# A change to a kernel

A Trainium2 kernel in Tile for eight cores. Each change is traced through the code before it is run; then its result is given, and at the end why.

## The inputs

From the reference program:

~~~python
D_MODEL = 2048
BATCH = 1
SEQ = 256
DEPTH = 2
N_A_LAYERS = DEPTH // 2
N_B_LAYERS = DEPTH - N_A_LAYERS
SSM_EXPAND = 2
D_INNER = SSM_EXPAND * D_MODEL
SSM_HEAD_DIM = 64
SSM_HEADS = D_INNER // SSM_HEAD_DIM
SSM_GROUPS = 8
SSM_HEADS_PER_GROUP = SSM_HEADS // SSM_GROUPS
SSM_STATE = 128
CONV_K = 4
SSD_CHUNK = 256
CONV_DIM = D_INNER + 2 * SSM_GROUPS * SSM_STATE
A_IN_DIM = D_INNER + CONV_DIM + SSM_HEADS
GNORM_GROUPS = SSM_GROUPS
ATT_HEADS = 16
ATT_HEAD_DIM = D_MODEL // ATT_HEADS
ATT_WIDTH = ATT_HEADS * ATT_HEAD_DIM
B_IN_DIM = 2 * ATT_WIDTH
KV_DIM = 2 * ATT_WIDTH
MOBA_BLOCK = 256
MOBA_TOPK = 3
Q_CHUNK = 32
ROPE_THETA = 10000.0
EPS = 1e-5
kernel_name = "yoco_mamba2_moba_hybrid"
_drawn_inputs = setup_float32
def setup_float32(seed: int = 0) -> dict:
    key = jax.random.key(0)
    ks = jax.random.split(key, 20)
    f32 = jnp.float32
    def nrm(k, shape, scale):
        return jax.random.normal(k, shape, f32) * scale
    def gain(k, shape):
        return 1.0 + 0.01 * jax.random.normal(k, shape, f32)
    dt = jnp.exp(jax.random.uniform(ks[5], (N_A_LAYERS, SSM_HEADS), f32)
                 * (math.log(0.1) - math.log(0.001)) + math.log(0.001))
    dt_bias = dt + jnp.log(-jnp.expm1(-dt))
    return {
        "x": jax.random.normal(ks[0], (BATCH, SEQ, D_MODEL), f32),
        "a_norm_g": gain(ks[1], (N_A_LAYERS, D_MODEL)),
        "a_w_in": nrm(ks[2], (N_A_LAYERS, D_MODEL, A_IN_DIM), D_MODEL ** -0.5),
        "a_conv_w": nrm(ks[3], (N_A_LAYERS, CONV_K, CONV_DIM), CONV_K ** -0.5),
        "a_conv_b": nrm(ks[4], (N_A_LAYERS, CONV_DIM), 0.01),
        "a_dt_bias": dt_bias,
        "a_A_log": jnp.log(jax.random.uniform(ks[6], (N_A_LAYERS, SSM_HEADS), f32, 1.0, 16.0)),
        "a_D": 1.0 + 0.1 * jax.random.normal(ks[7], (N_A_LAYERS, SSM_HEADS), f32),
        "a_gnorm_g": gain(ks[8], (N_A_LAYERS, D_INNER)),
        "a_w_out": nrm(ks[9], (N_A_LAYERS, D_INNER, D_MODEL), D_INNER ** -0.5),
        "kv_norm_g": gain(ks[10], (D_MODEL,)),
        "w_kv": nrm(ks[11], (D_MODEL, KV_DIM), D_MODEL ** -0.5),
        "b_norm_g": gain(ks[12], (N_B_LAYERS, D_MODEL)),
        "b_w_in": nrm(ks[13], (N_B_LAYERS, D_MODEL, B_IN_DIM), D_MODEL ** -0.5),
        "b_w_out": nrm(ks[14], (N_B_LAYERS, ATT_WIDTH, D_MODEL), ATT_WIDTH ** -0.5),
        "final_norm_g": gain(ks[15], (D_MODEL,)),
    }
def setup_float32(seed=0):
    import zlib
    import numpy as np
    out = dict(_drawn_inputs(seed))
    spreads = {}
    factors = {'a_norm_g': 5.022,
     'a_conv_b': 5.757,
     'a_gnorm_g': 7.993,
     'kv_norm_g': 8.0,
     'b_norm_g': 8.0,
     'final_norm_g': 166.176,
     'a_D': 12.813}
    for name, (base, spread) in spreads.items():
        noise = np.random.default_rng([zlib.crc32(name.encode()), seed]).standard_normal(out[name].shape)
        drawn = base * np.exp(spread * noise) if base else spread * noise
        out[name] = __import__('jax').numpy.asarray(drawn.astype(out[name].dtype))
    for name, factor in factors.items():
        out[name] = (out[name] * factor).astype(out[name].dtype)
    return out
def setup_inputs():
    return {k: jnp.asarray(v).astype(jnp.bfloat16) for k, v in setup_float32(0).items()}
~~~

## The kernel

This version passes the check below.

~~~python
from contextlib import ExitStack
import numpy as np
import ml_dtypes
import concourse.bass as bass
from concourse import mybir
BF = mybir.dt.bfloat16
F = mybir.dt.float32
H = mybir.dt.float16
AL = mybir.AluOpType
AF = mybir.ActivationFunctionType
AX = mybir.AxisListType
GROUPS = [list(range(8))]
EPS = 1e-5
def input_shard_spec():
    return {
        "a_w_out": (None, None, ("core_a", "core_b", "hbm")),
        "b_w_out": (None, None, ("core_a", "core_b", "hbm")),
        "final_norm_g": (("core_a", "core_b", "hbm"),),
        "a_gnorm_g": (None, ("core_a", "core_b", "hbm")),
        "a_D": (None, ("core_a", "core_b", "hbm")),
        "a_dt_bias": (None, ("core_a", "core_b", "hbm")),
        "a_A_log": (None, ("core_a", "core_b", "hbm")),
    }
def _consts():
    ident = np.eye(128, dtype=np.float32)
    t = np.arange(128)
    up = (t[:, None] <= t[None, :]).astype(np.float32)
    u01 = np.concatenate([up, np.ones((128, 128), np.float32)], axis=1)
    low = (t[:, None] > t[None, :]).astype(np.float32)
    inv = 10000.0 ** (-np.arange(0, 128, 2, dtype=np.float64) / 128)
    ang = np.arange(256, dtype=np.float64)[:, None] * inv[None, :]
    cos, sin = np.cos(ang), np.sin(ang)
    cosf = cos.reshape(2, 128, 64)
    sinf = np.concatenate([-sin, sin], axis=1).reshape(2, 128, 128)
    cb = np.concatenate([u01, low], axis=1)
    ch = np.concatenate([cosf[0], cosf[1], sinf[0], sinf[1]], axis=1)
    return ident.astype(ml_dtypes.bfloat16), cb.astype(ml_dtypes.bfloat16), ch.astype(np.float16)
def kernel(tc, ins, outs):
    nc = tc.nc
    out = outs[0]
    ib_np, cb_np, ch_np = _consts()
    c_ib = nc.inline_tensor(ib_np, name="c_ib")
    c_bf = nc.inline_tensor(cb_np, name="c_bf")
    c_h = nc.inline_tensor(ch_np, name="c_h")
    x = ins["x"][0]
    w_in = ins["a_w_in"][0]
    ET = mybir.EngineType
    with tc.sbuf_pool(name="sb", bufs=1) as sb, \
            tc.psum_pool(name="pb", bufs=4) as pb, tc.psum_pool(name="pt", bufs=2) as pt, \
            tc.psum_pool(name="pm", bufs=2) as pm, ExitStack() as es:
        esa = es.enter_context(ExitStack())
        sa = esa.enter_context(tc.sbuf_pool(name="sa", bufs=1))
        wk = esa.enter_context(tc.sbuf_pool(name="wka", bufs=2))
        def S(name, shape, dt=BF, tag=None):
            return sb.tile(shape, dt, name=name, tag=tag or name)
        def SA(name, shape, dt=BF):
            return sa.tile(shape, dt, name=name)
        xs_in = SA("x_tok", [128, 2, 2048])
        idb = S("idb", [128, 128])
        cbt = S("cbt", [128, 384])
        mneg = S("mneg", [128, 128])
        cht = S("cht", [128, 384], H)
        idh = S("idh", [128, 128], H)
        maskt = S("maskt", [128, 128], H)
        rowa = SA("rowa", [16, 128])
        rows = SA("rows", [5, 768])
        rowk = SA("rowk", [36, 128])
        wx = [S("wx%d" % i, [128, 4, 512], tag="w%d" % i) for i in range(4)]
        wz = [S("wzk%d" % i, [128, 4, 512], tag="wz%d" % i) for i in range(4)]
        wbc = [S("wbc%d" % b, [128, 16, 128], tag="bc%d" % b) for b in range(2)]
        wd = SA("wd", [128, 16, 8])
        wo = S("wo", [128, 32, 256])
        wq0 = [S("wq0%d" % i, [128, 8, 256]) for i in range(4)]
        xown = S("xown", [128, 2, 256])
        fg = S("fg", [128, 256])
        par = S("par", [128, 3, 8])
        Y = [S("Y%d" % i, [128, 8, 256], H) for i in range(4)]
        RG = [S("RG%d" % h, [128, 8, 1], F) for h in range(2)]
        X = [S("X0", [128, 2, 8, 128], H), S("X1", [128, 8, 256], H)]
        QX = [S("QX%d" % h, [128, 8, 256], H) for h in range(2)]
        SS = [S("SS%d" % h, [128, 8, 1], F) for h in range(2)]
        O = [S("O%d" % i, [128, 8, 128], H) for i in range(4)]
        FN = [S("FN%d" % i, [128, 2, 8, 65], F) for i in range(2)]
        cc = es.enter_context(tc.collective(replica_groups=GROUPS, sems=14,
                                            shared_outs=[t[:] for t in Y + RG + X + SS + O + FN]))
        es.enter_context(tc.manual_schedule(engines={ET.PE, ET.Activation, ET.DVE, ET.SP, ET.Pool}))
        semi = [0]
        pend = []
        def allgather(dst, src, more=False):
            if pend:
                s, inc, dsts = pend.pop()
            else:
                s, inc, dsts = cc.sems[semi[0]], 0, []
                semi[0] += 1
            inc += cc.remote_dma_broadcast_einops(dst, src, remote_sem=s, repeat="R p f -> S p R f")
            dsts = dsts + [dst]
            if more:
                pend.append((s, inc, dsts))
            else:
                cc.wait_inc(s, inc, acquire=dsts)
        XC = ((0, 512), (512, 1024), (1024, 1536), (1536, 2048))
        pidp = nc.gpsimd.partition_id()
        nc.scalar.dma_start(out=idb[:], in_=c_ib[:, :])
        nc.scalar.preload_act_table_set("natural_log_exp_and_others")
        for a, b in XC:
            nc.sync.dma_start(out=xs_in[:, :, a:b], in_=x[:, a:b].rearrange("(h p) c -> p h c", p=128))
            if a == 0:
                nc.sync.dma_start(out=rowa[:], in_=ins["a_norm_g"][0].rearrange("(k c) -> k c", c=128))
        pid = nc.sync.partition_id()
        dum = S("dum", [128, 512])
        nc.vector.memset(dum[:], 0.0)
        cw = ins["a_conv_w"][0]
        cbias = ins["a_conv_b"]
        nc.gpsimd.dma_start(out=rows[0:4, 512:768].rearrange("t (a c) -> t a c", a=2),
                            in_=cw[:, 4096:6144].rearrange("t (a g c) -> t a g c", a=2, g=8)[:, :, bass.ds(pidp, 1), :].rearrange("t a g c -> t a (g c)"))
        nc.gpsimd.dma_start(out=rows[4:5, 512:768].rearrange("t (a c) -> t a c", a=2),
                            in_=cbias[:, 4096:6144].rearrange("t (a g c) -> t a g c", a=2, g=8)[:, :, bass.ds(pidp, 1), :].rearrange("t a g c -> t a (g c)"))
        nc.gpsimd.dma_start(out=rows[0:4, 0:512], in_=cw[:, bass.ds(pidp * 512, 512)])
        nc.gpsimd.dma_start(out=rows[4:5, 0:512], in_=cbias[:, bass.ds(pidp * 512, 512)])
        nc.gpsimd.dma_start(out=par[:, 2], in_=ins["a_D"][0:1, :].broadcast_to([128, 8]))
        nc.gpsimd.dma_start(out=rowk[32:36, :], in_=ins["a_gnorm_g"][0].rearrange("(k c) -> k c", c=128))
        nc.gpsimd.dma_start(out=rowk[0:16, :], in_=ins["kv_norm_g"].rearrange("(k c) -> k c", c=128))
        nc.gpsimd.dma_start(out=rowk[16:32, :], in_=ins["b_norm_g"][0].rearrange("(k c) -> k c", c=128))
        nc.gpsimd.tensor_copy(idh[:], idb[:])
        nc.gpsimd.tensor_copy(xown[:], xs_in[:, :, bass.ds(pidp * 256, 256)])
        def wld(dst, src):
            nc.sync.dma_start(out=dst, in_=src.rearrange("(k p) c -> p k c", p=128))
        def ld_x(k, a, b):
            wld(wx[k][:, :, a:b], w_in[k * 512:k * 512 + 512, bass.ds(pid * 512 + (4096 + a), b - a)])
        ld_x(0, 0, 256)
        ld_x(0, 256, 512)
        nc.sync.dma_start(out=par[:, 0], in_=ins["a_dt_bias"][0:1, :].broadcast_to([128, 8]))
        nc.sync.dma_start(out=par[:, 1], in_=ins["a_A_log"][0:1, :].broadcast_to([128, 8]))
        ld_x(1, 0, 256)
        ld_x(1, 256, 512)
        wld(wd[:], w_in[:, bass.ds(pid * 8 + 10240, 8)])
        ld_x(2, 0, 512)
        nc.sync.dma_start(out=cbt[:], in_=c_bf[:, :])
        ld_x(3, 0, 512)
        wld(wbc[0][:], w_in[:, bass.ds(pid * 128 + 8192, 128)])
        wld(wbc[1][:], w_in[:, bass.ds(pid * 128 + 9216, 128)])
        nc.sync.dma_start(out=cht[:], in_=c_h[:, :])
        for k in range(0, 16, 4):
            wld(wz[k // 4][:], w_in[k * 128:k * 128 + 512, bass.ds(pid * 512, 512)])
        wot = ins["a_w_out"][0]
        for k in range(0, 32, 16):
            wld(wo[:, k:k + 16], wot[k * 128:k * 128 + 2048, :])
        wkv = ins["w_kv"]
        bwi = ins["b_w_in"][0]
        wld(wq0[2][:], wkv[0:1024, bass.ds(pid * 256, 256)])
        ident = idb[:]
        u01 = cbt[:, 0:256]
        low = cbt[:, 256:384]
        identh = idh[:]
        mask = maskt[:]
        cosf = [cht[:, 0:64], cht[:, 64:128]]
        sinf = [cht[:, 128:256], cht[:, 256:384]]
        ones = S("ones", [128, 1])
        nc.vector.memset(ones[:], 1.0)
        nhalf = S("nhalf", [128, 2], F)
        nc.vector.memset(nhalf[:], -0.5)
        ub = SA("ub", [128, 6, 260], H)
        nc.vector.memset(ub[:, :, 0:4], 0.0)
        def warm(n):
            for _ in range(n):
                pw = pm.tile([128, 512], F, name="pw", tag="m")
                nc.tensor.matmul(pw[:], lhsT=dum[:, 0:128], rhs=dum[:], start=True, stop=True)
        warm(5)
        ga = SA("ga", [128, 16], F)
        pga = pt.tile([128, 512], BF, name="pga", tag="tr")
        nc.tensor.transpose(pga[:, 0:16], rowa[:], ident[0:16, 0:16])
        nc.vector.tensor_scalar(ga[:], pga[:, 0:16], 2.0 ** -4, None, op0=AL.mult)
        ssx = S("ssx", [128, 2, 4], F)
        hT = SA("hT", [128, 16, 256], H)
        hTs = SA("hTs", [128, 16, 256], H)
        def sumsq(c, h, eng):
            a, b = XC[c]
            jk = wk.tile([128, 512], BF, name="jk", tag="jk%d" % eng)
            xd = xs_in[:, h, a:b]
            if eng == 0:
                nc.scalar.activation(jk[:], xd, AF.Square, accum_out=ssx[:, h, c:c + 1])
            else:
                nc.vector.scalar_tensor_tensor(jk[:], xd, 1.0, xd, op0=AL.mult, op1=AL.mult, accum_out=ssx[:, h, c:c + 1])
        for kk in range(8):
            pool, tag = ((pb, "big"), (pb, "big"), (pt, "tr"), (pm, "m"))[kk // 2]
            ph = pool.tile([128, 2, 256], BF, name="ph", tag=tag)
            for i in range(2):
                k = kk * 2 + i
                for h in range(2):
                    nc.tensor.transpose(ph[:, i, h * 128:(h + 1) * 128], xs_in[:, h, k * 128:(k + 1) * 128], ident)
            if kk % 2 == 0:
                nc.vector.tensor_tensor(hT[:, 2 * kk:2 * kk + 2], ph[:], ga[:, 2 * kk:2 * kk + 2].unsqueeze(2).broadcast_to([128, 2, 256]), op=AL.mult)
            else:
                for i in range(2):
                    k = kk * 2 + i
                    nc.scalar.activation(hT[:, k], ph[:, i], AF.Copy, scale=ga[:, k:k + 1])
                if kk < 4:
                    sumsq(kk // 2, 0, 0)
                    sumsq(kk // 2, 1, 1)
        for c in (2, 3):
            sumsq(c, 0, 0)
            sumsq(c, 1, 1)
        msx = S("msx", [128, 2], F)
        nc.vector.tensor_reduce(msx[:], ssx[:], axis=AX.X, op=AL.add)
        msy = S("msy", [128, 2], F)
        nc.vector.tensor_scalar(msy[:], msx[:], 2.0 ** -8 / 2048, EPS * 2.0 ** -8, op0=AL.mult, op1=AL.add)
        rx = S("rx", [128, 2], F)
        nc.gpsimd.tensor_tensor(rx[:], msy[:], nhalf[:], op=AL.pow)
        pxs = {}
        def proj_xs(j, k0, k1):
            if k0 == 0:
                pxs[j] = pb.tile([128, 256], F, name="pxs", tag="big")
            for k in range(k0, k1):
                nc.tensor.matmul(pxs[j][:], lhsT=wx[k // 4][:, k % 4, j * 128:(j + 1) * 128], rhs=hT[:, k],
                                 start=(k == 0), stop=(k == 15))
        for j in range(4):
            proj_xs(j, 0, 4)
        aneg = S("aneg", [128, 8], F)
        nc.scalar.activation(aneg[:], par[:, 1], AF.Exp)
        for j in range(2):
            proj_xs(j, 4, 8)
        for j in range(2, 4):
            proj_xs(j, 4, 8)
        pcv = pm.tile([128, 160], BF, name="pcv", tag="m")
        for j in range(6):
            nc.tensor.transpose(pcv[:, j * 16:j * 16 + 5], rows[:, j * 128:(j + 1) * 128], ident[0:5, 0:5])
        nc.tensor.transpose(pcv[:, 96:132], rowk[:], ident[0:36, 0:36])
        cvec2 = S("cvec2", [128, 4], F)
        gsrc = S("gsrc", [128, 2, 16], F)
        cvec = SA("cvec", [128, 6, 5], F)
        nc.vector.tensor_copy(cvec[:], pcv[:, 0:96].rearrange("p (j t) -> p j t", j=6)[:, :, 0:5])
        nc.vector.tensor_copy(gsrc[:].rearrange("p a b -> p (a b)"), pcv[:, 96:128])
        nc.vector.tensor_scalar(cvec2[:], pcv[:, 128:132], 2.0 ** -10, None, op0=AL.mult)
        pdt = pm.tile([128, 512], F, name="pdt", tag="m")
        for k in range(16):
            for h in range(2):
                nc.tensor.matmul(pdt[:, h * 8:h * 8 + 8], lhsT=hT[:, k, h * 128:(h + 1) * 128], rhs=wd[:, k],
                                 start=(k == 0 and h == 0), stop=(k == 15), skip_group_check=True)
        rx16 = S("rx16", [128, 2], H)
        nc.vector.tensor_copy(rx16[:], rx[:])
        prb = pm.tile([128, 512], F, name="prb", tag="m")
        for h in range(2):
            nc.tensor.matmul(prb[:, h * 128:(h + 1) * 128], lhsT=rx16[:, h:h + 1].broadcast_to([128, 128]), rhs=ident,
                             start=(h == 0), stop=True, skip_group_check=True)
        rbc = S("rbc", [128, 256], H)
        nc.scalar.copy(rbc[:], prb[:, 0:256])
        def scale_h(q):
            nc.vector.tensor_tensor(hTs[:, 4 * q:4 * q + 4], hT[:, 4 * q:4 * q + 4], rbc[:].unsqueeze(1).broadcast_to([128, 4, 256]), op=AL.mult)
        pbc = [pt.tile([128, 256], F, name="pbc", tag="tr") for _ in range(2)]
        def proj_b(b, k0, k1):
            for k in range(k0, k1):
                nc.tensor.matmul(pbc[b][:], lhsT=wbc[b][:, k], rhs=hTs[:, k], start=(k == 0), stop=(k == 15))
        for j in range(4):
            proj_xs(j, 8, 12)
        for j in range(4):
            proj_xs(j, 12, 16)
        G = S("G", [128, 2, 16, 128])
        def gain_rows(c, a, b):
            nc.scalar.copy(G[:, c, a:b], gsrc[:, c, a:b].unsqueeze(2).broadcast_to([128, b - a, 128]))
        dcv = SA("dcv", [128, 2, 4, 128])
        dts = S("dts", [128, 2, 8], F)
        for h in range(2):
            nc.vector.scalar_tensor_tensor(dts[:, h], pdt[:, h * 8:h * 8 + 8], rx[:, h:h + 1], par[:, 0], op0=AL.mult, op1=AL.add)
        scale_h(0)
        dab = S("dab", [128, 2, 8], F)
        nc.scalar.activation(dab[:], dts[:], AF.Abs)
        dex = S("dex", [128, 2, 8], F)
        nc.scalar.activation(dex[:], dab[:], AF.Exp, scale=-1.0)
        dln = S("dln", [128, 2, 8], F)
        nc.scalar.activation(dln[:], dex[:], AF.Ln, bias=1.0)
        dt = S("dt", [128, 2, 8], F)
        nc.vector.scalar_tensor_tensor(dt[:], dts[:], 0.0, dln[:], op0=AL.max, op1=AL.add)
        av = S("av", [128, 2, 8])
        nc.vector.scalar_tensor_tensor(av[:], dt[:], -1.0, aneg[:].unsqueeze(1).broadcast_to([128, 2, 8]), op0=AL.mult, op1=AL.mult)
        La = SA("La", [128, 2, 8, 128])
        for q in range(4):
            eng = nc.vector if q < 2 else nc.gpsimd
            eng.tensor_tensor(La[:, :, 2 * q:2 * q + 2], low.unsqueeze(1).unsqueeze(1).broadcast_to([128, 2, 2, 128]),
                              av[:, :, 2 * q:2 * q + 2].unsqueeze(3).broadcast_to([128, 2, 2, 128]), op=AL.mult)
        for q in range(1, 4):
            scale_h(q)
        for t in range(4):
            nc.gpsimd.tensor_scalar(dcv[:, 0, t], ident, cvec[:, 5, t:t + 1], None, op0=AL.mult)
        for t in range(4):
            nc.gpsimd.tensor_scalar(dcv[:, 1, t], ident, cvec[:, 3, t:t + 1], None, op0=AL.mult)
        nc.gpsimd.tensor_scalar(maskt[:], cbt[:, 0:128], 2.0 ** -5, None, op0=AL.mult)
        dcol = S("dcol", [128, 4], F)
        dpar = par[:, 2].rearrange("p (j i) -> p j i", i=2)
        nc.gpsimd.tensor_scalar(dcol[0:64, :], dpar[0:64, :, 0], 2.0 ** -5, None, op0=AL.mult)
        nc.gpsimd.tensor_scalar(dcol[64:128, :], dpar[64:128, :, 1], 2.0 ** -5, None, op0=AL.mult)
        dD = SA("dD", [128, 4, 128], H)
        for j in range(4):
            nc.gpsimd.tensor_scalar(dD[:, j], ident, dcol[:, j:j + 1], None, op0=AL.mult)
        cx = SA("cx", [128, 6, 256], H)
        accs = {}
        def conv_dve(*tiles):
            for j in tiles:
                accs[j] = wk.tile([128, 256], H, name="cacc", tag="cacc%d" % j)
                nc.vector.tensor_scalar(accs[j][:], ub[:, j, 4:260], cvec[:, j, 3:4], cvec[:, j, 4:5], op0=AL.mult, op1=AL.add)
            for t in (2, 1, 0):
                for j in tiles:
                    nacc = wk.tile([128, 256], H, name="cacc", tag="cacc%d" % j)
                    nc.vector.scalar_tensor_tensor(nacc[:], ub[:, j, 1 + t:257 + t], cvec[:, j, t:t + 1], accs[j][:], op0=AL.mult, op1=AL.add)
                    accs[j] = nacc
        def silu_dve(j):
            nc.scalar.activation(cx[:, j], accs[j][:], AF.Silu)
        def conv_pe(j, d):
            pcn = pt.tile([128, 256], F, name="pcn", tag="tr")
            for t in (3, 2, 1, 0):
                nc.tensor.matmul(pcn[:], lhsT=dcv[:, d, t], rhs=ub[:, j, 1 + t:257 + t], start=(t == 3), stop=(t == 0))
            accs[j] = pcn
        def silu_pe(j):
            nc.scalar.activation(cx[:, j], accs[j][:], AF.Silu, bias=cvec[:, j, 4:5])
        ed = SA("ed", [128, 8, 3, 128], H)
        mt = ed
        def decay(r):
            pd = pm.tile([128, 512], F, name="pd", tag="m")
            nc.tensor.matmul(pd[:, 0:256], lhsT=La[:, 0, r], rhs=u01, start=True, stop=False, skip_group_check=True)
            nc.tensor.matmul(pd[:, 128:256], lhsT=av[:, 1, r:r + 1].broadcast_to([128, 128]), rhs=u01[:, 0:128],
                             start=False, stop=True, skip_group_check=True)
            nc.tensor.matmul(pd[:, 256:384], lhsT=La[:, 1, r], rhs=u01[:, 0:128], start=False, stop=True, skip_group_check=True)
            nc.scalar.activation(ed[:, r].rearrange("p a b -> p (a b)"), pd[:, 0:384], AF.Exp)
        cbx = {}
        def mixes(r, eng):
            eng.tensor_tensor(mt[:, r:r + 2], ed[:, r:r + 2], cbx["m"][:].unsqueeze(1).broadcast_to([128, 2, 3, 128]), op=AL.mult)
        xdt = SA("xdt", [128, 2, 8, 64], H)
        def xdt_pair(q):
            px = pt.tile([128, 2, 2, 128], H, name="px", tag="tr")
            for h in range(2):
                for i in range(2):
                    nc.tensor.transpose(px[:, h, i], cx[:, 2 * q + i, h * 128:(h + 1) * 128], identh)
            for h in range(2):
                nc.vector.tensor_tensor(xdt[:, h, 4 * q:4 * q + 4], px[:, h].rearrange("p j (i d) -> p (j i) d", i=2),
                                        dt[:, h, 4 * q:4 * q + 4].unsqueeze(2).broadcast_to([128, 4, 64]), op=AL.mult)
        def y_pair(h, q):
            blocks = [(0, 0)] if h == 0 else [(0, 1), (1, 2)]
            for i in range(2):
                j = 2 * q + i
                nc.tensor.matmul(py[h, q][:, i], lhsT=dD[:, j], rhs=cx[:, j, h * 128:(h + 1) * 128],
                                 start=(i == 0), stop=False, skip_group_check=True)
                for r in (2 * j, 2 * j + 1):
                    po = (r % 2) * 64
                    for n, (s, b) in enumerate(blocks):
                        nc.tensor.matmul(py[h, q][po:po + 64, i], lhsT=xdt[:, s, r], rhs=mt[:, r, b],
                                         start=False, stop=(n == len(blocks) - 1), skip_group_check=True)
        yg = [SA("yg%d" % h, [128, 4, 128], F) for h in range(2)]
        gate_sz = [[None, None], [None, None]]
        def gate_z(h, q):
            zp = pz[h, q][:]
            sz = wk.tile([128, 2, 128], H, name="sz", tag="sz%d" % q)
            nc.scalar.activation(sz[:], zp, AF.Silu)
            gate_sz[h][q] = sz
        def gate_y(h, q):
            yn = wk.tile([128, 2, 128], H, name="yn", tag="yn")
            for i in range(2):
                nc.vector.scalar_tensor_tensor(yn[:, i], py[h, q][:, i], cvec2[:, 2 * q + i:2 * q + i + 1], gate_sz[h][q][:, i],
                                               op0=AL.mult, op1=AL.mult)
            allgather(Y[2 * h + q][:], yn[:].rearrange("p a b -> p (a b)"), more=(q == 1))
            nc.vector.tensor_tensor(yg[h][:, 2 * q:2 * q + 2], py[h, q][:], gate_sz[h][q][:], op=AL.mult)
            sq = wk.tile([128, 2, 128], BF, name="sq", tag="sq%d" % q)
            nc.scalar.activation(sq[:], yg[h][:, 2 * q:2 * q + 2], AF.Square)
            return sq
        def gate_norm(h, sqs):
            pss = pm.tile([128, 512], F, name="pss", tag="m")
            for j in range(4):
                nc.tensor.matmul(pss[:, 0:1], lhsT=sqs[j // 2][:, j % 2], rhs=ones[:], start=(j == 0), stop=(j == 3))
            ms = wk.tile([128, 1], F, name="ms", tag="ms")
            nc.vector.tensor_scalar(ms[:], pss[:, 0:1], 2.0 ** -20 / 512, EPS * 2.0 ** -30, op0=AL.mult, op1=AL.add)
            rg = wk.tile([128, 1], F, name="rg", tag="rg")
            nc.gpsimd.tensor_tensor(rg[:], ms[:], nhalf[:, 0:1], op=AL.pow)
            allgather(RG[h][:], rg[:])
        py = {}
        pz = {}
        def proj_z(h, j, k0=0, k1=16):
            if j % 2 == 0 and k0 == 0:
                pz[h, j // 2] = pb.tile([128, 2, 128], F, name="pz", tag="big")
            for k in range(k0, k1):
                nc.tensor.matmul(pz[h, j // 2][:, j % 2], lhsT=wz[k // 4][:, k % 4, j * 128:(j + 1) * 128], rhs=hTs[:, k, h * 128:(h + 1) * 128],
                                 start=(k == 0 and j % 2 == 0), stop=(k == 15), skip_group_check=True)
        for j in range(4):
            nc.vector.tensor_tensor(ub[:, j, 4:260], pxs[j][:], rbc[:], op=AL.mult)
        decay(0)
        decay(1)
        proj_b(0, 0, 8)
        decay(2)
        decay(3)
        proj_b(0, 8, 16)
        conv_dve(0, 1)
        nc.scalar.copy(ub[:, 4, 4:260], pbc[0][:])
        decay(4)
        decay(5)
        proj_b(1, 0, 4)
        decay(6)
        decay(7)
        nc.scalar.preload_act_table_set("silu_and_others")
        proj_b(1, 4, 16)
        conv_dve(4, 2)
        nc.scalar.copy(ub[:, 5, 4:260], pbc[1][:])
        for j in range(2):
            proj_z(0, j, 0, 4)
        conv_pe(5, 0)
        conv_pe(3, 1)
        silu_dve(0)
        silu_dve(4)
        silu_pe(5)
        silu_dve(1)
        silu_pe(3)
        silu_dve(2)
        gain_rows(0, 0, 8)
        wq1 = [S("wq1%d" % i, [128, 8, 256], tag="w%d" % i) for i in range(4)]
        def ld_vz(i):
            w, c0 = ((wkv, 2048), (bwi, 2048))[i // 2]
            k = (i % 2) * 8
            nc.gpsimd.dma_start(out=wq1[i][:], in_=w[k * 128:k * 128 + 1024, bass.ds(pidp * 256 + c0, 256)].rearrange("(k p) c -> p k c", p=128))
        def ld_k(i):
            nc.gpsimd.dma_start(out=wq0[2 + i][:], in_=wkv[i * 1024:i * 1024 + 1024, bass.ds(pidp * 256, 256)].rearrange("(k p) c -> p k c", p=128))
        def ld_wb(i):
            nc.gpsimd.dma_start(out=wb[i][:], in_=ins["b_w_out"][0, i * 1024:i * 1024 + 1024, :].rearrange("(k p) c -> p k c", p=128))
        def y_tile(h, q):
            py[h, q] = pb.tile([128, 2, 128], F, name="py", tag="big")
            y_pair(h, q)
        for j in range(2):
            proj_z(0, j, 4, 8)
        pcb = pm.tile([128, 512], F, name="pcb", tag="m")
        nc.tensor.matmul(pcb[:, 0:256], lhsT=cx[:, 4, 0:128], rhs=cx[:, 5], start=True, stop=True, skip_group_check=True)
        nc.tensor.matmul(pcb[:, 256:384], lhsT=cx[:, 4, 128:256], rhs=cx[:, 5, 128:256], start=False, stop=True, skip_group_check=True)
        cbm = SA("cbm", [128, 3, 128], H)
        nc.vector.tensor_tensor(cbm[:, 0], pcb[:, 0:128], mask, op=AL.mult)
        nc.vector.tensor_scalar(cbm[:, 1], pcb[:, 128:256], 2.0 ** -5, None, op0=AL.mult)
        cbx["m"] = cbm
        nc.vector.tensor_tensor(cbm[:, 2], pcb[:, 256:384], mask, op=AL.mult)
        mixes(0, nc.vector)
        mixes(2, nc.vector)
        mixes(4, nc.gpsimd)
        mixes(6, nc.gpsimd)
        mtmp = SA("mtmp", [128, 128])
        nc.gpsimd.tensor_tensor(mtmp[:], low, ident, op=AL.add)
        nc.gpsimd.tensor_scalar(mneg[:], mtmp[:], -1.0, 1e30, op0=AL.add, op1=AL.mult)
        proj_z(0, 2, 0, 8)
        for k0 in (8, 12):
            proj_z(0, 0, k0, k0 + 4)
            proj_z(0, 1, k0, k0 + 4)
        proj_z(0, 2, 8, 16)
        xdt_pair(0)
        proj_z(0, 3)
        gate_z(0, 0)
        y_tile(0, 0)
        xdt_pair(1)
        gain_rows(0, 8, 12)
        gate_z(0, 1)
        gain_rows(0, 12, 16)
        sq0 = gate_y(0, 0)
        proj_z(1, 0)
        y_tile(0, 1)
        sq1 = gate_y(0, 1)
        gain_rows(1, 0, 4)
        proj_z(1, 1)
        y_tile(1, 0)
        gate_norm(0, (sq0, sq1))
        ld_k(1)
        gate_z(1, 0)
        gain_rows(1, 4, 8)
        gain_rows(1, 8, 16)
        sq0 = gate_y(1, 0)
        proj_z(1, 2)
        proj_z(1, 3)
        gate_z(1, 1)
        y_tile(1, 1)
        sq1 = gate_y(1, 1)
        wb = [S("wb%d" % i, [128, 8, 256], tag="wz%d" % i) for i in range(2)]
        xn = S("xn", [128, 2, 256], H)
        acc = [S("acc%d" % i, [128, 256], F) for i in range(2)]
        pws = {}
        def w_group(h, r):
            w_mm(h, r)
            w_acc(h, r)
        def w_mm(h, r):
            pws[h, r] = pw = pb.tile([128, 256], F, name="pwo", tag="big")
            for j in range(4):
                nc.tensor.matmul(pw[:], lhsT=Y[2 * h + j // 2][:, r, (j % 2) * 128:(j % 2 + 1) * 128], rhs=wo[:, 4 * r + j],
                                 start=(j == 0), stop=(j == 3))
        def w_acc(h, r):
            pw = pws[h, r]
            c = RG[h][:, r]
            if r == 0:
                nc.vector.scalar_tensor_tensor(acc[0][:], pw[:], c, xown[:, h], op0=AL.mult, op1=AL.add)
            elif r == 1:
                nc.scalar.activation(acc[1][:], pw[:], AF.Copy, scale=c)
            else:
                a = acc[r % 2]
                nc.vector.scalar_tensor_tensor(a[:], pw[:], c, a[:], op0=AL.mult, op1=AL.add)
        def w_sum(h):
            nc.vector.tensor_tensor(xn[:, h], acc[0][:], acc[1][:], op=AL.add)
        def x_send(h):
            pxt = pt.tile([128, 2, 128], H, name="pxt", tag="tr")
            for ct in range(2):
                nc.tensor.transpose(pxt[:, ct], xn[:, h, ct * 128:(ct + 1) * 128], identh)
            g = wk.tile([128, 2, 128], H, name="gx", tag="gx")
            if h == 0:
                for ct in range(2):
                    nc.scalar.copy(g[:, ct], pxt[:, ct])
                    allgather(X[0][:, ct], g[:, ct])
            else:
                nc.scalar.copy(g[:], pxt[:])
                allgather(X[1][:], g[:].rearrange("p a b -> p (a b)"), more=True)
        def ss_send(h):
            sq = wk.tile([128, 256], BF, name="sqn", tag="sqn")
            ssp = wk.tile([128, 1], F, name="ssp", tag="ssp")
            nc.scalar.activation(sq[:], xn[:, h], AF.Square, accum_out=ssp[:])
            allgather(SS[h][:], ssp[:])
        KX = [S("KX%d" % h, [128, 8, 256], H, tag="bc%d" % h) for h in range(2)]
        def gain_x(h, c, i0=0, i1=4):
            for i in range(i0, i1):
                if h == 0:
                    nc.vector.tensor_tensor((KX, QX)[c][0][:, 2 * i:2 * i + 2].rearrange("p r (t n) -> p r t n", t=2),
                                            X[0][:, :, 2 * i:2 * i + 2].rearrange("p t r n -> p r t n"),
                                            G[:, c, 4 * i:4 * i + 4].rearrange("p (r t) n -> p r t n", t=2), op=AL.mult)
                    continue
                nc.vector.tensor_tensor((KX, QX)[c][h][:, 2 * i:2 * i + 2].rearrange("p a b -> p (a b)"),
                                        X[h][:, 2 * i:2 * i + 2].rearrange("p a b -> p (a b)"),
                                        G[:, c, 4 * i:4 * i + 4].rearrange("p a b -> p (a b)"), op=AL.mult)
        def gain_k0(t, i, act=False):
            out = KX[0][:, 4 * i:4 * i + 4, t * 128:(t + 1) * 128]
            if act:
                for r in range(4):
                    k = 8 * i + 2 * r + t
                    nc.scalar.activation(out[:, r], X[0][:, t, 4 * i + r], AF.Copy, scale=gsrc[:, 0, k:k + 1])
            else:
                nc.vector.tensor_tensor(out, X[0][:, t, 4 * i:4 * i + 4],
                                        G[:, 0].rearrange("p (r t) n -> p r t n", t=2)[:, 4 * i:4 * i + 4, t], op=AL.mult)
        for r in range(4):
            w_group(0, r)
        gate_norm(1, (sq0, sq1))
        nc.scalar.preload_act_table_set("exp_and_others")
        esa.close()
        wk = es.enter_context(tc.sbuf_pool(name="wkb", bufs=2, reuse_waits="tile"))
        def ld_q(i):
            nc.vector.memset(wq0[i][:, 0, 0:1], 0.0)
            wld(wq0[i][:], bwi[i * 1024:i * 1024 + 1024, bass.ds(pid * 256, 256)])
        w_group(0, 4)
        ld_q(0)
        for r in range(5, 8):
            w_group(0, r)
        w_sum(0)
        w_group(1, 0)
        w_mm(1, 1)
        x_send(0)
        w_acc(1, 1)
        ss_send(0)
        ld_vz(0)
        ld_vz(1)
        w_group(1, 2)
        ld_q(1)
        for r in range(3, 6):
            w_group(1, r)
        w_mm(1, 6)
        w_mm(1, 7)
        gain_k0(0, 0)
        gain_k0(0, 1)
        w_acc(1, 6)
        gain_k0(1, 0)
        gain_k0(1, 1, act=True)
        w_acc(1, 7)
        w_sum(1)
        KT = S("KT", [128, 2, 2, 128], H)
        V = S("V", [128, 2, 256], H)
        SC = 128 ** -0.5
        A = [{}, {}]
        def rn_chain(h):
            d = A[h]
            ssum = wk.tile([128, 1], F, name="ssum", tag="ssum")
            nc.vector.tensor_reduce(ssum[:], SS[h][:].rearrange("p a b -> p (a b)"), axis=AX.X, op=AL.add)
            msn = wk.tile([128, 1], F, name="msn", tag="msn")
            nc.vector.tensor_scalar(msn[:], ssum[:], 1.0 / 2048, EPS, op0=AL.mult, op1=AL.add)
            d["rn"] = rn = wk.tile([128, 1], F, name="rn", tag="rn")
            nc.gpsimd.tensor_tensor(rn[:], msn[:], nhalf[:, 0:1], op=AL.pow)
            d["pqk"] = {i: pb.tile([128, 256], F, name="pqk", tag="big") for i in (1, 0)}
            d["rq"] = {}
            d["pv"] = pb.tile([128, 256], F, name="pv", tag="big")
            d["pz"] = pb.tile([128, 256], F, name="pz2", tag="big")
        def rn_post(h):
            d = A[h]
            d["rnh"] = rnh = wk.tile([128, 1], F, name="rnh", tag="rnh")
            nc.vector.tensor_scalar(rnh[:], d["rn"][:], 0.5, None, op0=AL.mult)
            d["rn16"] = rn16 = wk.tile([128, 1], H, name="rn16", tag="rn16")
            nc.vector.tensor_copy(rn16[:], d["rn"][:])
        def rn_bcast(h):
            d = A[h]
            prn = pm.tile([128, 512], F, name="prn", tag="m")
            nc.tensor.matmul(prn[:, 0:128], lhsT=d["rn16"][:, 0:1].broadcast_to([128, 128]), rhs=identh, start=True, stop=True)
            d["rnb"] = rnb = wk.tile([128, 128], F, name="rnb", tag="rnb")
            nc.scalar.copy(rnb[:], prn[:, 0:128])
        def lx(t, k):
            return t[:, k // 2, (k % 2) * 128:(k % 2 + 1) * 128]
        def proj_qk(h, i):
            src = QX[h] if i == 0 else KX[h]
            ks = list(range(0, 16, 2)) + list(range(9, 16, 2)) + list(range(1, 8, 2)) if (h, i) == (0, 1) else range(16)
            for k in ks:
                nc.tensor.matmul(A[h]["pqk"][i][:], lhsT=lx(src, k), rhs=wq0[2 * i + k // 8][:, k % 8],
                                 start=(k == ks[0]), stop=(k == ks[-1]))
        def proj_v(h, k0=0, k1=16):
            for k in range(k0, k1):
                nc.tensor.matmul(A[h]["pv"][:], lhsT=lx(KX[h], k), rhs=wq1[k // 8][:, k % 8],
                                 start=(k == 0), stop=(k == 15), skip_group_check=True)
        def v_evac(h):
            nc.scalar.activation(V[:, h], A[h]["pv"][:], AF.Copy, scale=A[h]["rnh"][:, 0:1])
        def proj_zt(h, ct, k0=0, k1=16):
            for k in range(k0, k1):
                nc.tensor.matmul(A[h]["pz"][:, ct * 128:(ct + 1) * 128], lhsT=wq1[2 + k // 8][:, k % 8, ct * 128:(ct + 1) * 128],
                                 rhs=lx(QX[h], k), start=(k == 0 and ct == 0), stop=(k == 15), skip_group_check=True)
        def rope(h, i):
            d = A[h]
            qk = wk.tile([128, 2, 2, 64], H, name="qk", tag="qk%d" % i)
            nc.scalar.activation(qk[:].rearrange("p a b c -> p (a b c)"), d["pqk"][i][:], AF.Copy, scale=d["rn"][:, 0:1])
            ra = wk.tile([128, 2, 2, 64], H, name="ra", tag="ra%d" % i)
            rb = wk.tile([128, 2, 2, 64], H, name="rb", tag="rb%d" % i)
            cs = cosf[h].unsqueeze(1).unsqueeze(1).broadcast_to([128, 2, 2, 64])
            nc.vector.tensor_tensor(ra[:], qk[:], cs, op=AL.mult)
            for b in range(2):
                sn = sinf[h][:, b * 64:(b + 1) * 64].unsqueeze(1).broadcast_to([128, 2, 64])
                nc.vector.tensor_tensor(rb[:, :, b], qk[:, :, 1 - b], sn, op=AL.mult)
            d["rq"][i] = rq = wk.tile([128, 2, 128], H, name="rq", tag="rq%d" % i)
            nc.vector.tensor_tensor(rq[:].rearrange("p a c -> p (a c)"), ra[:].rearrange("p a b c -> p (a b c)"),
                                    rb[:].rearrange("p a b c -> p (a b c)"), op=AL.add)
        def qk_t(h, i):
            d = A[h]
            ptq = pt.tile([128, 2, 128], H, name="ptq", tag="tr")
            for hd in range(2):
                nc.tensor.transpose(ptq[:, hd], d["rq"][i][:, hd], identh)
            if i == 0:
                d["qT"] = qT = wk.tile([128, 2, 128], H, name="qT", tag="qT")
                nc.vector.tensor_copy(qT[:], ptq[:])
            else:
                nc.scalar.copy(KT[:, :, h], ptq[:])
        def zgate(h):
            d = A[h]
            d["zr"] = zr = wk.tile([128, 2, 128], H, name="zr2", tag="zr2")
            nc.vector.tensor_tensor(zr[:], d["pz"][:].rearrange("p (a b) -> p a b", a=2),
                                    d["rnb"][:].unsqueeze(1).broadcast_to([128, 2, 128]), op=AL.mult)
            d["th"] = th = wk.tile([128, 2, 128], H, name="zt2", tag="zt2")
            nc.scalar.activation(th[:], zr[:], AF.Tanh, scale=0.5)
        def zgate2(h):
            d = A[h]
            d["sz"] = sz = wk.tile([128, 2, 128], H, name="sz2", tag="sz2")
            nc.vector.scalar_tensor_tensor(sz[:], d["th"][:], 1.0, d["zr"][:], op0=AL.add, op1=AL.mult)
        def scores(h):
            d = A[h]
            n = (h + 1) * 128
            psc = [pm.tile([128, 256], F, name="psc", tag="m") for _ in range(2)]
            for hd in range(2):
                nc.tensor.matmul(psc[hd][:, 0:n], lhsT=d["qT"][:, hd], rhs=KT[:, hd].rearrange("p a b -> p (a b)")[:, 0:n],
                                 start=True, stop=False, skip_group_check=True)
                nc.tensor.matmul(psc[hd][:, n - 128:n], lhsT=ident, rhs=mneg, start=False, stop=True, skip_group_check=True)
            mx = wk.tile([128, 2], F, name="mx", tag="mx")
            nmx = wk.tile([128, 2], F, name="nmx", tag="nmx")
            sm = wk.tile([128, 2], F, name="sm", tag="sm")
            rs = wk.tile([128, 2], F, name="rs", tag="rs")
            pe = wk.tile([128, 2, 256], H, name="pe", tag="pe")
            d["pn"] = pn = wk.tile([128, 2, 256], H, name="pn", tag="pn")
            for hd in range(2):
                nc.vector.tensor_reduce(mx[:, hd:hd + 1], psc[hd][:, 0:n], axis=AX.X, op=AL.max)
                nc.vector.tensor_scalar(nmx[:, hd:hd + 1], mx[:, hd:hd + 1], -SC, None, op0=AL.mult)
                nc.scalar.activation(pe[:, hd, 0:n], psc[hd][:, 0:n], AF.Exp, bias=nmx[:, hd:hd + 1], scale=SC,
                                     accum_out=sm[:, hd:hd + 1])
            for hd in range(2):
                nc.vector.reciprocal(rs[:, hd:hd + 1], sm[:, hd:hd + 1])
                nc.vector.tensor_scalar(pn[:, hd, 0:n], pe[:, hd, 0:n], rs[:, hd:hd + 1], None, op0=AL.mult)
        def pv_t(h):
            d = A[h]
            n = (h + 1) * 128
            d["pT"] = pT = wk.tile([128, 2, 256], H, name="pT", tag="pT")
            for hd in range(2):
                ptp = pt.tile([128, 256], H, name="ptp", tag="tr")
                for b in range(h + 1):
                    nc.tensor.transpose(ptp[:, b * 128:(b + 1) * 128], d["pn"][:, hd, b * 128:(b + 1) * 128], identh)
                if hd == 0:
                    nc.vector.tensor_copy(pT[:, hd, 0:n], ptp[:, 0:n])
                else:
                    nc.scalar.copy(pT[:, hd, 0:n], ptp[:, 0:n])
        def pv_o(h):
            d = A[h]
            pT = d["pT"]
            for hd in range(2):
                poo = pm.tile([128, 128], F, name="poo", tag="m")
                for b in range(h + 1):
                    nc.tensor.matmul(poo[:], lhsT=V[:, b, hd * 128:(hd + 1) * 128], rhs=pT[:, hd, b * 128:(b + 1) * 128],
                                     start=(b == 0), stop=(b == h))
                oT = wk.tile([128, 128], H, name="oT", tag="oT%d" % hd)
                nc.vector.tensor_tensor(oT[:], poo[:], d["sz"][:, hd], op=AL.mult)
                allgather(O[2 * h + hd][:], oT[:])
        def b_res(h):
            A[h]["pf"] = [pb.tile([128, 128], F, name="pf", tag="big") for _ in range(2)]
            for c in range(2):
                nc.tensor.matmul(A[h]["pf"][c][:], lhsT=identh, rhs=xn[:, h, c * 128:(c + 1) * 128], start=True, stop=False)
        def b_out(h, hd, c):
            for r in range(8):
                k = 2 * r + hd
                nc.tensor.matmul(A[h]["pf"][c][:], lhsT=O[2 * h + hd][:, r], rhs=wb[k // 8][:, k % 8, c * 128:(c + 1) * 128],
                                 start=False, stop=(hd == 1 and r == 7))
        def b_send(h, c):
            pf = A[h]["pf"][c]
            sqf = wk.tile([128, 128], BF, name="sqf", tag="sqf%d" % c)
            pay = wk.tile([128, 65], F, name="pay", tag="pay%d" % c)
            nc.vector.scalar_tensor_tensor(pay[:, 0:64].bitcast(H), pf[:], 2.0 ** -7, fg[:, c * 128:(c + 1) * 128], op0=AL.mult, op1=AL.mult)
            nc.scalar.activation(sqf[:], pf[:], AF.Square, accum_out=pay[:, 64:65])
            if c == 0:
                A[h]["fsem"] = cc.sems[semi[0]]
                semi[0] += 1
                A[h]["finc"] = 0
            A[h]["finc"] += cc.remote_dma_broadcast_einops(FN[h][:, c], pay[:], remote_sem=A[h]["fsem"], repeat="R p f -> S p R f")
            if c == 1:
                cc.wait_inc(A[h]["fsem"], A[h]["finc"], acquire=[FN[h][:]])
        ceps = S("ceps", [128, 2], F)
        nc.gpsimd.memset(ceps[:, 0:1], EPS)
        nc.gpsimd.memset(ceps[:, 1:2], 7 * float(np.log(2.0)))
        def final(h):
            fs = wk.tile([128, 1], F, name="fs", tag="fs")
            fl = wk.tile([128, 1], F, name="fl", tag="fl")
            rf = wk.tile([128, 1], F, name="rf", tag="rf")
            nc.vector.tensor_reduce(fs[:], FN[h][:, :, :, 64:65].rearrange("p c a b -> p (c a b)"), axis=AX.X, op=AL.add)
            nc.scalar.activation(fl[:], fs[:], AF.Ln, bias=ceps[:, 0:1], scale=1.0 / 2048)
            nc.scalar.activation(rf[:], fl[:], AF.Exp, bias=ceps[:, 1:2], scale=-0.5)
            fo = wk.tile([128, 8, 2, 128], BF, name="fo", tag="fo")
            for a, b, eng in (((0, 8, nc.sync),), ((0, 2, nc.sync), (2, 5, nc.scalar), (5, 8, nc.sync)))[h]:
                nc.vector.tensor_scalar(fo[:, a:b, 0], FN[h][:, 0, a:b, 0:64].bitcast(H), rf[:, 0:1], None, op0=AL.mult)
                if h == 0:
                    nc.scalar.activation(fo[:, a:b, 1], FN[h][:, 1, a:b, 0:64].bitcast(H), AF.Copy, scale=rf[:, 0:1])
                else:
                    nc.vector.tensor_scalar(fo[:, a:b, 1], FN[h][:, 1, a:b, 0:64].bitcast(H), rf[:, 0:1], None, op0=AL.mult)
                eng.dma_start(out=out[0, h * 128:(h + 1) * 128, a * 256:b * 256],
                              in_=fo[:, a:b].rearrange("p a b c -> p (a b c)"))
        rn_chain(0)
        proj_qk(0, 1)
        x_send(1)
        ss_send(1)
        ld_vz(2)
        ld_vz(3)
        gain_x(0, 1)
        rn_post(0)
        rope(0, 1)
        proj_qk(0, 0)
        rope(0, 0)
        rn_bcast(0)
        qk_t(0, 1)
        gain_x(1, 0)
        rn_chain(1)
        for i in range(2):
            ld_wb(i)
        nc.gpsimd.dma_start(out=fg[:], in_=ins["final_norm_g"].rearrange("(a c) -> a c", a=1).broadcast_to([128, 256]))
        proj_v(0)
        v_evac(0)
        qk_t(0, 0)
        gain_x(1, 1)
        rn_post(1)
        proj_qk(1, 1)
        scores(0)
        proj_zt(0, 0)
        proj_zt(0, 1)
        zgate(0)
        pv_t(0)
        rn_bcast(1)
        zgate2(0)
        rope(1, 1)
        proj_qk(1, 0)
        pv_o(0)
        rope(1, 0)
        proj_zt(1, 0)
        qk_t(1, 1)
        proj_zt(1, 1, 0, 10)
        qk_t(1, 0)
        proj_zt(1, 1, 10, 16)
        zgate(1)
        scores(1)
        zgate2(1)
        proj_v(1)
        v_evac(1)
        b_res(0)
        pv_t(1)
        b_out(0, 0, 0)
        pv_o(1)
        nc.scalar.preload_act_table_set("natural_log_exp_and_others")
        b_out(0, 0, 1)
        b_out(0, 1, 0)
        b_out(0, 1, 1)
        b_send(0, 0)
        b_send(0, 1)
        b_res(1)
        warm(3)
        b_out(1, 0, 0)
        b_out(1, 0, 1)
        b_out(1, 1, 0)
        b_out(1, 1, 1)
        b_send(1, 0)
        b_send(1, 1)
        final(0)
        final(1)
~~~

## The check

Each version is built for the chip and then run in the instruction-level simulator with its race detector on. The run must end, and the outputs must be finite and agree with the reference within bounds. A version can fail by a data race, a semaphore race, a deadlock, NaN or inf, wrong values, a read of memory that it has not written, or a refusal by the build. The simulator fills memory that was never written with NaN and refuses most reads of bytes that still belong to an earlier tile. Tile gives a tile its slot at its first write; tiles of one tag take their slots in the order in which the code first writes them, while other ready work may be reordered; a deadlock over slots is found when the kernel is built.

## Change 1, to the kernel above

~~~diff
--- before.py
+++ after.py
@@ -80,7 +80,7 @@
         QX = [S("QX%d" % h, [128, 8, 256], H) for h in range(2)]
         SS = [S("SS%d" % h, [128, 8, 1], F) for h in range(2)]
         O = [S("O%d" % i, [128, 8, 128], H) for i in range(4)]
-        FN = [S("FN%d" % i, [128, 2, 8, 65], F) for i in range(2)]
+        FN = [S("FN%d" % i, [128, 2, 8, 130], H) for i in range(2)]
         cc = es.enter_context(tc.collective(replica_groups=GROUPS, sems=14,
                                             shared_outs=[t[:] for t in Y + RG + X + SS + O + FN]))
         es.enter_context(tc.manual_schedule(engines={ET.PE, ET.Activation, ET.DVE, ET.SP, ET.Pool}))
@@ -161,6 +161,10 @@
         nc.vector.memset(nhalf[:], -0.5)
         ub = SA("ub", [128, 6, 260], H)
         nc.vector.memset(ub[:, :, 0:4], 0.0)
+        ceps = S("ceps", [128, 3], F)
+        nc.vector.memset(ceps[:, 0:1], EPS)
+        nc.vector.memset(ceps[:, 1:2], 7 * float(np.log(2.0)))
+        nc.vector.memset(ceps[:, 2:3], EPS / 8)
         def warm(n):
             for _ in range(n):
                 pw = pm.tile([128, 512], F, name="pw", tag="m")
@@ -561,17 +565,16 @@
         gain_k0(1, 0)
         gain_k0(1, 1, act=True)
         w_acc(1, 7)
-        w_sum(1)
         KT = S("KT", [128, 2, 2, 128], H)
         V = S("V", [128, 2, 256], H)
         SC = 128 ** -0.5
         A = [{}, {}]
         def rn_chain(h):
             d = A[h]
-            ssum = wk.tile([128, 1], F, name="ssum", tag="ssum")
-            nc.vector.tensor_reduce(ssum[:], SS[h][:].rearrange("p a b -> p (a b)"), axis=AX.X, op=AL.add)
+            mjk = wk.tile([128, 8], F, name="mjk", tag="mjk")
             msn = wk.tile([128, 1], F, name="msn", tag="msn")
-            nc.vector.tensor_scalar(msn[:], ssum[:], 1.0 / 2048, EPS, op0=AL.mult, op1=AL.add)
+            nc.scalar.activation(mjk[:], SS[h][:].rearrange("p a b -> p (a b)"), AF.Identity, bias=ceps[:, 2:3], scale=1.0 / 2048,
+                                 accum_out=msn[:])
             d["rn"] = rn = wk.tile([128, 1], F, name="rn", tag="rn")
             nc.gpsimd.tensor_tensor(rn[:], msn[:], nhalf[:, 0:1], op=AL.pow)
             d["pqk"] = {i: pb.tile([128, 256], F, name="pqk", tag="big") for i in (1, 0)}
@@ -643,7 +646,7 @@
             d = A[h]
             d["sz"] = sz = wk.tile([128, 2, 128], H, name="sz2", tag="sz2")
             nc.vector.scalar_tensor_tensor(sz[:], d["th"][:], 1.0, d["zr"][:], op0=AL.add, op1=AL.mult)
-        def scores(h):
+        def scores(h, mid=None):
             d = A[h]
             n = (h + 1) * 128
             psc = [pm.tile([128, 256], F, name="psc", tag="m") for _ in range(2)]
@@ -662,6 +665,8 @@
                 nc.vector.tensor_scalar(nmx[:, hd:hd + 1], mx[:, hd:hd + 1], -SC, None, op0=AL.mult)
                 nc.scalar.activation(pe[:, hd, 0:n], psc[hd][:, 0:n], AF.Exp, bias=nmx[:, hd:hd + 1], scale=SC,
                                      accum_out=sm[:, hd:hd + 1])
+            if mid:
+                mid()
             for hd in range(2):
                 nc.vector.reciprocal(rs[:, hd:hd + 1], sm[:, hd:hd + 1])
                 nc.vector.tensor_scalar(pn[:, hd, 0:n], pe[:, hd, 0:n], rs[:, hd:hd + 1], None, op0=AL.mult)
@@ -700,9 +705,9 @@
         def b_send(h, c):
             pf = A[h]["pf"][c]
             sqf = wk.tile([128, 128], BF, name="sqf", tag="sqf%d" % c)
-            pay = wk.tile([128, 65], F, name="pay", tag="pay%d" % c)
-            nc.vector.scalar_tensor_tensor(pay[:, 0:64].bitcast(H), pf[:], 2.0 ** -7, fg[:, c * 128:(c + 1) * 128], op0=AL.mult, op1=AL.mult)
-            nc.scalar.activation(sqf[:], pf[:], AF.Square, accum_out=pay[:, 64:65])
+            pay = wk.tile([128, 130], H, name="pay", tag="pay%d" % c)
+            nc.vector.scalar_tensor_tensor(pay[:, 0:128], pf[:], 2.0 ** -7, fg[:, c * 128:(c + 1) * 128], op0=AL.mult, op1=AL.mult)
+            nc.scalar.activation(sqf[:], pf[:], AF.Square, accum_out=pay[:, 128:130].bitcast(F))
             if c == 0:
                 A[h]["fsem"] = cc.sems[semi[0]]
                 semi[0] += 1
@@ -710,32 +715,32 @@
             A[h]["finc"] += cc.remote_dma_broadcast_einops(FN[h][:, c], pay[:], remote_sem=A[h]["fsem"], repeat="R p f -> S p R f")
             if c == 1:
                 cc.wait_inc(A[h]["fsem"], A[h]["finc"], acquire=[FN[h][:]])
-        ceps = S("ceps", [128, 2], F)
-        nc.gpsimd.memset(ceps[:, 0:1], EPS)
-        nc.gpsimd.memset(ceps[:, 1:2], 7 * float(np.log(2.0)))
-        def final(h):
+        def final_r(h):
             fs = wk.tile([128, 1], F, name="fs", tag="fs")
             fl = wk.tile([128, 1], F, name="fl", tag="fl")
-            rf = wk.tile([128, 1], F, name="rf", tag="rf")
-            nc.vector.tensor_reduce(fs[:], FN[h][:, :, :, 64:65].rearrange("p c a b -> p (c a b)"), axis=AX.X, op=AL.add)
+            A[h]["rf"] = rf = wk.tile([128, 1], F, name="rf", tag="rf")
+            nc.vector.tensor_reduce(fs[:], FN[h][:, :, :, 128:130].rearrange("p c a b -> p (c a) b").bitcast(F).rearrange("p a b -> p (a b)"),
+                                    axis=AX.X, op=AL.add)
+            yield
             nc.scalar.activation(fl[:], fs[:], AF.Ln, bias=ceps[:, 0:1], scale=1.0 / 2048)
             nc.scalar.activation(rf[:], fl[:], AF.Exp, bias=ceps[:, 1:2], scale=-0.5)
+            yield
+        def final_o(h):
+            rf = A[h]["rf"]
             fo = wk.tile([128, 8, 2, 128], BF, name="fo", tag="fo")
-            for a, b, eng in (((0, 8, nc.sync),), ((0, 2, nc.sync), (2, 5, nc.scalar), (5, 8, nc.sync)))[h]:
-                nc.vector.tensor_scalar(fo[:, a:b, 0], FN[h][:, 0, a:b, 0:64].bitcast(H), rf[:, 0:1], None, op0=AL.mult)
-                if h == 0:
-                    nc.scalar.activation(fo[:, a:b, 1], FN[h][:, 1, a:b, 0:64].bitcast(H), AF.Copy, scale=rf[:, 0:1])
-                else:
-                    nc.vector.tensor_scalar(fo[:, a:b, 1], FN[h][:, 1, a:b, 0:64].bitcast(H), rf[:, 0:1], None, op0=AL.mult)
+            for a, b, eng in (((0, 4, nc.sync), (4, 8, nc.sync)), ((0, 2, nc.sync), (2, 5, nc.scalar), (5, 8, nc.sync)))[h]:
+                nc.vector.tensor_scalar(fo[:, a:b].rearrange("p r c n -> p c r n"), FN[h][:, :, a:b, 0:128], rf[:, 0:1], None, op0=AL.mult)
                 eng.dma_start(out=out[0, h * 128:(h + 1) * 128, a * 256:b * 256],
                               in_=fo[:, a:b].rearrange("p a b c -> p (a b c)"))
         rn_chain(0)
+        gain_x(0, 1, 0, 1)
+        w_sum(1)
         proj_qk(0, 1)
         x_send(1)
         ss_send(1)
         ld_vz(2)
         ld_vz(3)
-        gain_x(0, 1)
+        gain_x(0, 1, 1, 4)
         rn_post(0)
         rope(0, 1)
         proj_qk(0, 0)
@@ -766,11 +771,10 @@
         rope(1, 0)
         proj_zt(1, 0)
         qk_t(1, 1)
-        proj_zt(1, 1, 0, 10)
+        proj_zt(1, 1, 0, 5)
         qk_t(1, 0)
-        proj_zt(1, 1, 10, 16)
-        zgate(1)
-        scores(1)
+        proj_zt(1, 1, 5, 16)
+        scores(1, lambda: zgate(1))
         zgate2(1)
         proj_v(1)
         v_evac(1)
@@ -791,6 +795,11 @@
         b_out(1, 1, 0)
         b_out(1, 1, 1)
         b_send(1, 0)
+        f0, f1 = final_r(0), final_r(1)
+        next(f0)
         b_send(1, 1)
-        final(0)
-        final(1)
+        next(f0)
+        final_o(0)
+        next(f1)
+        next(f1)
+        final_o(1)
~~~

### Trace

**1. The hunks, in order.**
- FN: `[128, 2, 8, 65]` F becomes `[128, 2, 8, 130]` H. It stays in `shared_outs`.
- `ceps`: made earlier, three columns, filled by DVE. The old Pool fills go.
- `w_sum(1)`: removed before `rn_chain` and re-added after `rn_chain(0)` and one piece of `gain_x(0, 1)`.
- `rn_chain`: the DVE reduce and scale become one ACT Identity with `accum_out`. Tag `ssum` goes, `mjk` arrives.
- `scores`: gains a callback, used to place `zgate(1)`.
- `b_send`: `pay` becomes `[128, 130]` H, with the fp32 sum in 128:130.
- `final`: split into generator `final_r` and `final_o`.
- The first `proj_zt(1, 1)` call shortens from 0..10 to 0..5.
- Tail: `final_r(0)` starts before `b_send(1, 1)`.

**2. FN and pay layout.** Old row: 65·4 = 260 bytes. New row: 130·2 = 260 bytes. The fp16 data fills bytes 0..255 and the sum bytes 256..259, as before. `FN[h][:, c]` is [128, 8, 130] and `pay[:]` is [128, 130], both H, so "R p f -> S p R f" still has matching shapes. Both writers cover the whole payload before it is sent: DVE 0:128, ACT 128:130. The sum starts at byte 256, a multiple of 4. The accumulator is viewed as F, so it is not a 16-bit accumulation.

**3. Does the H view of the sum cause trouble in transit?** Viewed as fp16, the low half of an fp32 number can hold an all-ones exponent, a NaN pattern. The old F view of finite fp16 pairs could not. With 128 partitions, two payloads, two halves and eight cores, such patterns are likely. The remote DMA has H on both sides, so there is no cast and the bits are copied. Arithmetic reads only 0:128 as H and 128:130 as F, so no instruction computes on the NaN view. Whether the simulator inspects DMA data for NaN by dtype is not printed. This remains a residual risk without a deciding line.

**4. Reader strides.** `FN[h][:, :, :, 128:130]` has element steps c = 1040, a = 130, b = 1. Since 8·130 = 1040, (c a) merges to 16 at step 130. The bitcast gives 16 at step 65 fp32, offset 64, last dim 1. Flattening leaves 16 sums per partition: 8 cores times 2 column halves. The old reduce read the same 16 words. The output `fs` is F.

**5. The output operation.** For h=0, a=0, b=4, the input is [128, 2, 4, 128] with steps 1040, 130, 1. The output is `fo[:, 0:4]` permuted to [128, 2, 4, 128] with steps 128, 256, 1. Element (c, r, n) reaches `fo[:, r, c, n]`, as the old two instructions did. That is three free dims, SBUF to SBUF, with an F pointer scalar. For h=0 the pieces are 0..4 and 4..8; for h=1 they are 0..2, 2..5 and 5..8. Every `fo` byte is written before its store, and 4·256 = 1024 output columns match.

**6. Generators.** `final_r` has two yields. `next(f0)` is called twice: first the reduce, then Ln and Exp, stopping at the second yield. `A[h]["rf"]` is set in the first part, before `final_o(0)` reads it. `f1` also gets two calls before `final_o(1)`. No StopIteration is raised. Tags fs, fl, rf and fo each carry two tiles in two buffers.

**7. Can the early reduce block a peer?** DVE now waits for FN[0] before writing `pay` of `b_send(1, 1)`. FN[0] comes from `b_send(0, 0)` and `b_send(0, 1)`, which precede it on every core and need nothing from `b_send(1, 1)`. Their `wait_inc` precedes the reduce too. No cycle exists.

**8. rn_chain on ACT.** For 8 values, the sum of (SS/2048 + EPS/8) is sum/2048 + EPS, the old value. `mjk` [128, 8] matches the flattened SS. Bias is an F [128, 1] pointer. The Trainium skill's ScalarE page gives func(scale·in + bias), and its tables page says the accumulator adds fp32 results along the free dim. Identity is among the cheap functions in every set, so the exp set serves. ACT waits for SS[0], whose `ss_send(0)` lies earlier on every core; `rn_chain(1)` follows `ss_send(1)`, which clears the pending semaphore. No wait depends on later ACT work. Pool reads `msn` after ACT, a dependency Tile orders.

**9. ceps.** The memsets sit beside `nhalf`, well before `rn_chain(0)` reads column 2 and `final_r` columns 0 and 1. The tile lies in `sb`, which outlives `esa.close()`. It grows by 4 bytes; `mjk` is 32 bytes where `ssum` was 4. SBUF growth is trivial.

**10. w_sum(1) and gain_x.** DVE order is `w_acc(1, 7)`, `gain_x` i=0, `w_sum(1)`. `acc[0]` and `acc[1]` are untouched in between. `xn[:, 1]` is written before `x_send(1)`, `ss_send(1)` and `b_res(1)`. `gain_x` i=0 reads both halves of `X[0]`, which `gain_k0(0, 0)` and `gain_k0(1, 0)` already read on DVE, and G rows filled long before. Pieces 0..1 and 1..4 cover QX[0] before `proj_qk(0, 0)`.

**11. zgate(1) inside scores(1).** It runs after both Exps. Its `pz` is complete after `proj_zt(1, 1, 5, 16)`, and `rnb` comes from `rn_bcast(1)`. It allocates no PSUM. DVE does two maxima, zr, then the reciprocals; ACT does two Exps, then Tanh. The reciprocals need only Exp sums, so there is no cycle. `zgate2(1)` still follows.

**12. PSUM slots and the proj_zt split.** In `big`, first writes stay pqk, pqk, pz, pv for h=1. pv(1) takes pz(0)'s slot, freed by `zgate(0)`. `b_res(1)` later takes the slots of pz(1) and pv(1), freed by `zgate(1)` and `v_evac(1)`, both traced earlier. The split 0..5 and 5..16 covers k once each. Only ct=0, k=0 carries start, so the ct=1 sum is not cleared; `qk_t` transposes go to a `tr` tile in another bank.

**13. Forecast.** No certain fault was found. The riskiest new access is the fp32 sum travelling as two fp16 words. Its reading is closed by `.bitcast(F)` in `final_r`; only a dtype-based NaN inspection of the DMA would overturn that. The version is expected to pass.

Verdict before the run: it passes the check (chance of passing: 82 in 100).

### Result

The version produced NaN or inf.

~~~text
concourse.bass_interp.WorkerFailure: Worker process crashed during simulation: 1 (exit code 1), 2 (exit code 1), 4 (exit code 1), 5 (exit code 1)
Worker 1 raised bass_rust.NonfiniteError: pay_1429 has 1 nan elements, 0.006009615384615385%
(The other workers' errors are in this exception's `raised`, and on stderr.)
~~~

## Trying a fix

Step 3 of the trace names this fault and leaves it open. The share of 0.006009615384615385% is one element of 128·130 = 16640, the fp16 count of `pay`, so an fp32 sum in 128:130 holds a half that reads as an fp16 NaN. The payload and `FN` must carry an fp32 type.

~~~diff
--- before.py
+++ after.py
@@ -81,5 +81,5 @@
         SS = [S("SS%d" % h, [128, 8, 1], F) for h in range(2)]
         O = [S("O%d" % i, [128, 8, 128], H) for i in range(4)]
-        FN = [S("FN%d" % i, [128, 2, 8, 130], H) for i in range(2)]
+        FN = [S("FN%d" % i, [128, 2, 8, 65], F) for i in range(2)]
         cc = es.enter_context(tc.collective(replica_groups=GROUPS, sems=14,
                                             shared_outs=[t[:] for t in Y + RG + X + SS + O + FN]))
@@ -706,7 +706,7 @@
             pf = A[h]["pf"][c]
             sqf = wk.tile([128, 128], BF, name="sqf", tag="sqf%d" % c)
-            pay = wk.tile([128, 130], H, name="pay", tag="pay%d" % c)
-            nc.vector.scalar_tensor_tensor(pay[:, 0:128], pf[:], 2.0 ** -7, fg[:, c * 128:(c + 1) * 128], op0=AL.mult, op1=AL.mult)
-            nc.scalar.activation(sqf[:], pf[:], AF.Square, accum_out=pay[:, 128:130].bitcast(F))
+            pay = wk.tile([128, 65], F, name="pay", tag="pay%d" % c)
+            nc.vector.scalar_tensor_tensor(pay[:, 0:64].bitcast(H), pf[:], 2.0 ** -7, fg[:, c * 128:(c + 1) * 128], op0=AL.mult, op1=AL.mult)
+            nc.scalar.activation(sqf[:], pf[:], AF.Square, accum_out=pay[:, 64:65])
             if c == 0:
                 A[h]["fsem"] = cc.sems[semi[0]]
@@ -720,6 +720,5 @@
             fl = wk.tile([128, 1], F, name="fl", tag="fl")
             A[h]["rf"] = rf = wk.tile([128, 1], F, name="rf", tag="rf")
-            nc.vector.tensor_reduce(fs[:], FN[h][:, :, :, 128:130].rearrange("p c a b -> p (c a) b").bitcast(F).rearrange("p a b -> p (a b)"),
-                                    axis=AX.X, op=AL.add)
+            nc.vector.tensor_reduce(fs[:], FN[h][:, :, :, 64:65].rearrange("p c a b -> p (c a b)"), axis=AX.X, op=AL.add)
             yield
             nc.scalar.activation(fl[:], fs[:], AF.Ln, bias=ceps[:, 0:1], scale=1.0 / 2048)
@@ -730,5 +729,5 @@
             fo = wk.tile([128, 8, 2, 128], BF, name="fo", tag="fo")
             for a, b, eng in (((0, 4, nc.sync), (4, 8, nc.sync)), ((0, 2, nc.sync), (2, 5, nc.scalar), (5, 8, nc.sync)))[h]:
-                nc.vector.tensor_scalar(fo[:, a:b].rearrange("p r c n -> p c r n"), FN[h][:, :, a:b, 0:128], rf[:, 0:1], None, op0=AL.mult)
+                nc.vector.tensor_scalar(fo[:, a:b].rearrange("p r c n -> p c r n"), FN[h][:, :, a:b, 0:64].bitcast(H), rf[:, 0:1], None, op0=AL.mult)
                 eng.dma_start(out=out[0, h * 128:(h + 1) * 128, a * 256:b * 256],
                               in_=fo[:, a:b].rearrange("p a b c -> p (a b c)"))
~~~

The send reads 65 fp32 words. A pair of finite fp16 values never gives an all-ones fp32 exponent, since its high half would itself be an fp16 NaN, and the sum is an ordinary number. Rows stay 260 bytes, so space and semaphore counts are unchanged. The new risk is the bitcast of a [128, 2, b - a, 64] view, which should keep steps 1040, 130 and 1 in fp16. A fault in the output part, not reached so far, could still show; it looks unlikely. Chance of passing: 88 in 100.

The patched version passed the check.

The run confirms that the fp32 declaration with H views passes; it was not run on a chip, and no hunk was tested alone. The bytes sent are the same as before, so the patch only quiets the check. It gives up the fp16 declaration of `FN` and `pay` and keeps the merged output operation. "must carry an fp32 type" is too strong: `ssp` shows that a sum can travel as its own fp32 payload.

## Why change 1 failed

The check lists NaN or inf as a failure of its own, and the message counts the whole of `pay` as fp16 elements. So this packed tile has to be finite in the dtype of each view through which it is read, here H in the send's `pay[:]`, whether or not arithmetic uses that view. Before the change `pay` was F: its sum was an ordinary fp32 number, and finite fp16 pairs read as finite fp32 words.

On a chip only the checker objects, because the H-to-H send casts nothing and every reader takes the sum as F.

The trace in hindsight. Step 3 reached the place and then let it go. It noted that the low half can hold a NaN pattern, that such patterns are likely, and that the old F view could not, and set that aside as a "residual risk without a deciding line". Step 13 leaned on `.bitcast(F)` in `final_r`, which serves that reader but leaves the send, which reads `pay[:]` as H with no bitcast.

The printed code and check gave reason to choose the other way. The check lists NaN or inf beside wrong values, and `cc.remote_dma_broadcast_einops(FN[h][:, c], pay[:], ...)` reads the whole tile as H. Two halves, two payloads, 128 partitions and eight cores make 4096 sums. At about 1/32 each, if the low bits are evenly spread, some 128 NaN patterns are expected. The forecast should have been a failure by NaN or inf. Step 2 was right about the bytes and the matching dtypes of the two ends.

To carry over. When a change redeclares a packed payload's dtype, check which bit patterns each packed field can show in the dtype of each view through which it is read: here finite fp16 pairs were safe in a send that reads fp32, while an fp32 sum in a send that reads fp16 was not.
